# Tidying of bookkeeping names, an unused semaphore and argument, and conditional expressions in the two-layer trunk kernel

A Trainium2 kernel in raw Bass, reviewed for correctness before it was run.

## The reference

~~~python
import math
import jax, jax.numpy as jnp
from jax import lax
import numpy as np
D_MODEL = 1024
BATCH = 1
SEQ = 256
DEPTH = 2
MEM_LEN = 256
A_HEADS = 4
A_HEAD_DIM = 64
A_WIDTH = A_HEADS * A_HEAD_DIM
CHUNK = 128
MLA_HEADS = 8
MLA_NOPE = 64
MLA_ROPE = 32
MLA_V = 64
Q_LORA = 256
KV_LORA = 128
MLA_WIDTH = MLA_HEADS * MLA_V
Q_BLOCK = 128
ROPE_BASE = 10000.0
C_WIDTH = 256
CONV_W = 3
D_WIDTH = 256
POOL_WINDOWS = (2, 4, 8, 16)
D_GROUP = D_WIDTH // len(POOL_WINDOWS)
MIX_WIDTH = A_WIDTH + MLA_WIDTH + C_WIDTH + D_WIDTH
P_A = 2 * A_WIDTH
P_B = Q_LORA + KV_LORA + MLA_ROPE
P_C = 3 * C_WIDTH
P_D = D_WIDTH
P_IN = P_A + P_B + P_C + P_D
X_HEADS = 4
X_HEAD_DIM = D_MODEL // X_HEADS
N_EXPERTS = 16
N_GROUPS = 4
EXPERTS_PER_GROUP = N_EXPERTS // N_GROUPS
TOP_K = 2
D_FF_EXPERT = 256
ALPHA = (2 * DEPTH) ** 0.25
BETA = (8 * DEPTH) ** -0.25
EPS = 1e-6
kernel_name = "hybrid_headgroup_deepnorm_moe_trunk"
def layer_norm(x, g, b):
    xf = x.astype(jnp.float32)
    mu = jnp.mean(xf, -1, keepdims=True)
    var = jnp.mean(jnp.square(xf - mu), -1, keepdims=True)
    y = (xf - mu) * lax.rsqrt(var + EPS)
    return (y * g.astype(jnp.float32) + b.astype(jnp.float32)).astype(x.dtype)
def rms_norm(x, g):
    xf = x.astype(jnp.float32)
    y = xf * lax.rsqrt(jnp.mean(jnp.square(xf), -1, keepdims=True) + EPS)
    return (y * g.astype(jnp.float32)).astype(x.dtype)
def apply_rope(t, cos, sin):
    half = t.shape[-1] // 2
    t1, t2 = t[..., :half], t[..., half:]
    return jnp.concatenate([t1 * cos - t2 * sin, t2 * cos + t1 * sin], axis=-1)
def chunked_spatial_gating(za, v_norm_g, w_s, b_s):
    bsz, s_len, _ = za.shape
    z = jax.nn.gelu(za)
    u, v = jnp.split(z, 2, axis=-1)
    v = rms_norm(v, v_norm_g)
    n_chunks = s_len // CHUNK
    v = v.reshape(bsz, n_chunks, CHUNK, A_HEADS, A_HEAD_DIM)
    causal = jnp.tril(jnp.ones((CHUNK, CHUNK), dtype=bool))
    w = jnp.where(causal[None], w_s, 0)
    mixed = jnp.einsum('hts,bcshd->bcthd', w, v) + b_s.T[None, None, :, :, None]
    return u * mixed.reshape(bsz, s_len, A_WIDTH)
def latent_attention(zb, cos, sin, q_norm_g, w_uq, kv_norm_g, w_ukv):
    bsz, s_len, _ = zb.shape
    c_q = rms_norm(zb[..., :Q_LORA], q_norm_g)
    c_kv = rms_norm(zb[..., Q_LORA:Q_LORA + KV_LORA], kv_norm_g)
    k_rope = apply_rope(zb[..., Q_LORA + KV_LORA:], cos, sin)
    q = (c_q @ w_uq).reshape(bsz, s_len, MLA_HEADS, MLA_NOPE + MLA_ROPE)
    q_nope = q[..., :MLA_NOPE]
    q_rope = apply_rope(q[..., MLA_NOPE:], cos[:, :, None, :], sin[:, :, None, :])
    kv = (c_kv @ w_ukv).reshape(bsz, s_len, MLA_HEADS, MLA_NOPE + MLA_V)
    k_nope, v = kv[..., :MLA_NOPE], kv[..., MLA_NOPE:]
    scale = (MLA_NOPE + MLA_ROPE) ** -0.5
    n_blocks = s_len // Q_BLOCK
    key_idx = jnp.arange(s_len)
    def to_blocks(t):
        return jnp.moveaxis(t.reshape(bsz, n_blocks, Q_BLOCK, *t.shape[2:]), 1, 0)
    def attend(args):
        qn, qr, blk = args
        s = (jnp.einsum('bqhd,bkhd->bhqk', qn, k_nope)
             + jnp.einsum('bqhr,bkr->bhqk', qr, k_rope)).astype(jnp.float32) * scale
        q_idx = blk * Q_BLOCK + jnp.arange(Q_BLOCK)
        s = jnp.where(key_idx[None, :] <= q_idx[:, None], s, -jnp.inf)
        p = jax.nn.softmax(s, axis=-1).astype(v.dtype)
        return jnp.einsum('bhqk,bkhd->bqhd', p, v)
    o = lax.map(attend, (to_blocks(q_nope), to_blocks(q_rope), jnp.arange(n_blocks)))
    return jnp.moveaxis(o, 0, 1).reshape(bsz, s_len, MLA_WIDTH)
def short_gated_conv(zc, conv_w):
    b_gate, c_gate, h = jnp.split(zc, 3, axis=-1)
    y = lax.conv_general_dilated(
        c_gate * h, conv_w[:, None, :], window_strides=(1,), padding=[(CONV_W - 1, 0)],
        dimension_numbers=('NWC', 'WIO', 'NWC'), feature_group_count=C_WIDTH)
    return b_gate * y
def multiscale_pool(zd, pool_w, pool_scale):
    bsz, s_len, _ = zd.shape
    zf = zd.astype(jnp.float32)
    cs = jnp.concatenate([jnp.zeros((bsz, 1, D_WIDTH), jnp.float32), jnp.cumsum(zf, axis=1)], axis=1)
    t1 = jnp.arange(1, s_len + 1)
    outs = []
    for g, w in enumerate(POOL_WINDOWS):
        cs_g = cs[..., g * D_GROUP:(g + 1) * D_GROUP]
        lo = jnp.maximum(t1 - w, 0)
        win_sum = cs_g[:, 1:] - jnp.take(cs_g, lo, axis=1)
        count = jnp.minimum(t1, w).astype(jnp.float32)[None, :, None]
        outs.append(win_sum / count - zf[..., g * D_GROUP:(g + 1) * D_GROUP])
    pooled = jnp.stack(outs, axis=2).astype(zd.dtype)
    y = jnp.einsum('bsgc,gcd->bsgd', pooled, pool_w).reshape(bsz, s_len, D_WIDTH)
    return y * pool_scale
def hybrid_mixer(x, cos, sin, w_in, gmlp_v_norm_g, gmlp_w_s, gmlp_b_s, mla_q_norm_g, mla_w_uq,
                 mla_kv_norm_g, mla_w_ukv, conv_w, pool_w, pool_scale, w_out):
    z = x @ w_in
    za, zb, zc, zd = jnp.split(z, [P_A, P_A + P_B, P_A + P_B + P_C], axis=-1)
    ya = chunked_spatial_gating(za, gmlp_v_norm_g, gmlp_w_s, gmlp_b_s)
    yb = latent_attention(zb, cos, sin, mla_q_norm_g, mla_w_uq, mla_kv_norm_g, mla_w_ukv)
    yc = short_gated_conv(zc, conv_w)
    yd = multiscale_pool(zd, pool_w, pool_scale)
    y = jnp.concatenate([ya, yb, yc, yd], axis=-1)
    return y @ w_out
def memory_cross_attention(x, mem, wq, wk, wv, wo):
    bsz, s_len, _ = x.shape
    q = (x @ wq).reshape(bsz, s_len, X_HEADS, X_HEAD_DIM)
    k = (mem @ wk).reshape(bsz, -1, X_HEADS, X_HEAD_DIM)
    v = (mem @ wv).reshape(bsz, -1, X_HEADS, X_HEAD_DIM)
    s = jnp.einsum('bqhd,bkhd->bhqk', q, k).astype(jnp.float32) * (X_HEAD_DIM ** -0.5)
    p = jax.nn.softmax(s, axis=-1).astype(v.dtype)
    o = jnp.einsum('bhqk,bkhd->bqhd', p, v).reshape(bsz, s_len, D_MODEL)
    return o @ wo
def route_gates(xt, router_w, router_b):
    n_tok = xt.shape[0]
    scores = jax.nn.sigmoid((xt @ router_w).astype(jnp.float32))
    sel = scores + router_b.astype(jnp.float32)
    group_score = jnp.sum(lax.top_k(sel.reshape(n_tok, N_GROUPS, EXPERTS_PER_GROUP), TOP_K)[0], axis=-1)
    best_group = jnp.argmax(group_score, axis=-1)
    in_group = (jnp.arange(N_EXPERTS) // EXPERTS_PER_GROUP)[None, :] == best_group[:, None]
    _, idx = lax.top_k(jnp.where(in_group, sel, -jnp.inf), TOP_K)
    w = jnp.take_along_axis(scores, idx, axis=-1)
    w = w / jnp.sum(w, axis=-1, keepdims=True)
    return jnp.sum(jax.nn.one_hot(idx, N_EXPERTS, dtype=jnp.float32) * w[..., None], axis=1)
def grouped_moe(x, router_w, router_b, w_gate, w_up, w_down):
    bsz, s_len, d = x.shape
    xt = x.reshape(-1, d)
    gates = route_gates(xt, router_w, router_b).astype(x.dtype)
    out = jnp.zeros_like(xt)
    for e in range(N_EXPERTS):
        h = jax.nn.silu(xt @ w_gate[e]) * (xt @ w_up[e])
        out = out + gates[:, e:e + 1] * (h @ w_down[e])
    return out.reshape(bsz, s_len, d)
def setup_inputs(seed: int = 0) -> dict:
    key = jax.random.key(seed)
    keys = iter(jax.random.split(key, 40))
    L = DEPTH
    def nrm(shape, scale):
        return jax.random.normal(next(keys), shape, jnp.float32) * scale
    def gain(shape):
        return 1.0 + 0.05 * jax.random.normal(next(keys), shape, jnp.float32)
    x = nrm((BATCH, SEQ, D_MODEL), 1.0)
    mem = nrm((BATCH, MEM_LEN, D_MODEL), 1.0)
    positions = (jax.random.randint(next(keys), (BATCH, 1), 0, SEQ, dtype=jnp.int32)
                 + jnp.arange(SEQ, dtype=jnp.int32)[None, :])
    return {
        'x': x,
        'mem': mem,
        'positions': positions,
        'w_in': nrm((L, D_MODEL, P_IN), D_MODEL ** -0.5),
        'gmlp_v_norm_g': gain((L, A_WIDTH)),
        'gmlp_w_s': nrm((L, A_HEADS, CHUNK, CHUNK), CHUNK ** -0.5),
        'gmlp_b_s': 1.0 + 0.1 * nrm((L, A_HEADS, CHUNK), 1.0),
        'mla_q_norm_g': gain((L, Q_LORA)),
        'mla_w_uq': nrm((L, Q_LORA, MLA_HEADS * (MLA_NOPE + MLA_ROPE)), Q_LORA ** -0.5),
        'mla_kv_norm_g': gain((L, KV_LORA)),
        'mla_w_ukv': nrm((L, KV_LORA, MLA_HEADS * (MLA_NOPE + MLA_V)), KV_LORA ** -0.5),
        'conv_w': nrm((L, CONV_W, C_WIDTH), CONV_W ** -0.5),
        'pool_w': nrm((L, len(POOL_WINDOWS), D_GROUP, D_GROUP), D_GROUP ** -0.5),
        'pool_scale': gain((L, D_WIDTH)),
        'w_out': nrm((L, MIX_WIDTH, D_MODEL), BETA * MIX_WIDTH ** -0.5),
        'ln1_g': gain((L, D_MODEL)),
        'ln1_b': nrm((L, D_MODEL), 0.02),
        'xattn_wq': nrm((L, D_MODEL, D_MODEL), D_MODEL ** -0.5),
        'xattn_wk': nrm((L, D_MODEL, D_MODEL), D_MODEL ** -0.5),
        'xattn_wv': nrm((L, D_MODEL, D_MODEL), BETA * D_MODEL ** -0.5),
        'xattn_wo': nrm((L, D_MODEL, D_MODEL), BETA * D_MODEL ** -0.5),
        'ln2_g': gain((L, D_MODEL)),
        'ln2_b': nrm((L, D_MODEL), 0.02),
        'router_w': nrm((D_MODEL, N_EXPERTS), D_MODEL ** -0.5),
        'router_b': nrm((N_EXPERTS,), 0.01),
        'moe_w_gate': nrm((L, N_EXPERTS, D_MODEL, D_FF_EXPERT), D_MODEL ** -0.5),
        'moe_w_up': nrm((L, N_EXPERTS, D_MODEL, D_FF_EXPERT), D_MODEL ** -0.5),
        'moe_w_down': nrm((L, N_EXPERTS, D_FF_EXPERT, D_MODEL), BETA * D_FF_EXPERT ** -0.5),
        'ln3_g': gain((L, D_MODEL)),
        'ln3_b': nrm((L, D_MODEL), 0.02),
    }
def reference(x, mem, positions, w_in, gmlp_v_norm_g, gmlp_w_s, gmlp_b_s, mla_q_norm_g, mla_w_uq,
              mla_kv_norm_g, mla_w_ukv, conv_w, pool_w, pool_scale, w_out, ln1_g, ln1_b,
              xattn_wq, xattn_wk, xattn_wv, xattn_wo, ln2_g, ln2_b, router_w, router_b,
              moe_w_gate, moe_w_up, moe_w_down, ln3_g, ln3_b):
    inv_freq = ROPE_BASE ** (-jnp.arange(0, MLA_ROPE, 2, dtype=jnp.float32) / MLA_ROPE)
    ang = positions.astype(jnp.float32)[..., None] * inv_freq
    cos = jnp.cos(ang).astype(x.dtype)
    sin = jnp.sin(ang).astype(x.dtype)
    for l in range(DEPTH):
        h = hybrid_mixer(x, cos, sin, w_in[l], gmlp_v_norm_g[l], gmlp_w_s[l], gmlp_b_s[l],
                         mla_q_norm_g[l], mla_w_uq[l], mla_kv_norm_g[l], mla_w_ukv[l],
                         conv_w[l], pool_w[l], pool_scale[l], w_out[l])
        x = layer_norm(ALPHA * x + h, ln1_g[l], ln1_b[l])
        h = memory_cross_attention(x, mem, xattn_wq[l], xattn_wk[l], xattn_wv[l], xattn_wo[l])
        x = layer_norm(ALPHA * x + h, ln2_g[l], ln2_b[l])
        h = grouped_moe(x, router_w, router_b, moe_w_gate[l], moe_w_up[l], moe_w_down[l])
        x = layer_norm(ALPHA * x + h, ln3_g[l], ln3_b[l])
    return x
_drawn_inputs = setup_inputs
def setup_inputs(seed=0):
    import zlib
    import numpy as np
    out = dict(_drawn_inputs(seed))
    spreads = {}
    factors = {'gmlp_v_norm_g': 3.59, 'mla_q_norm_g': 6.28, 'mla_kv_norm_g': 5.335}
    for name, (base, spread) in spreads.items():
        noise = np.random.default_rng([zlib.crc32(name.encode()), seed]).standard_normal(out[name].shape)
        drawn = base * np.exp(spread * noise) if base else spread * noise
        out[name] = __import__('jax').numpy.asarray(drawn.astype(out[name].dtype))
    for name, factor in factors.items():
        out[name] = (out[name] * factor).astype(out[name].dtype)
    return out
~~~

## The kernel before

This version passed the check below.

Parts that the change does not touch are left out, as marked.

~~~python
from contextlib import ExitStack
import numpy as np
import concourse.bass as bass
from concourse import mybir
F32 = mybir.dt.float32
F32R = mybir.dt.float32r
BF16 = mybir.dt.bfloat16
I32 = mybir.dt.int32
ALU = mybir.AluOpType
ACT = mybir.ActivationFunctionType
AX_X = mybir.AxisListType.X
P = 128
CHUNK = 128
A_HEADS, A_DIM = 4, 64
MLA_HEADS, NOPE, ROPE, MLA_V = 8, 64, 32, 64
ROPE_BASE = 10000.0
POOL_WINDOWS = (2, 4, 8, 16)
PAD = max(POOL_WINDOWS)
CONV_W = 3
X_HEADS = 4
N_GROUPS, PER_GROUP = 4, 4
EPS = 1e-6
MLA_SCALE = float(NOPE + ROPE) ** -0.5
GELU_CUBIC = 0.044715
GELU_SCALE = float(np.sqrt(2.0 / np.pi))
MASKED = -1e30
TWO_PI = 2.0 * np.pi
TURN_HI = float(np.float32(6.28125))
TURN_MID = float(np.float32(np.round((TWO_PI - 6.28125) * 2.0**21) / 2.0**21))
TURN_LO = float(np.float32(TWO_PI - TURN_HI - TURN_MID))
ROUND_MAGIC = 1.5 * 2.0**23
PI_BELOW = 3.1415925
RAW_SLOTS = 6
SPLIT_SLOTS = 2
IN_UNITS = ["cq", "ckv", "v", "u", "b", "c", "h", "d"]
U_K = len(IN_UNITS)
K_EARLY = 3
U_OUT = U_K + K_EARLY
OUT_CHUNKS = [(6, 2), (0, 2), (8, 2), (2, 2), (4, 1), (5, 1)]
U_K_LATE = U_OUT + len(OUT_CHUNKS)
K_UNITS = [U_K, U_K + 1, U_K + 2, U_K_LATE]
U_V = U_K_LATE + 1
U_Q = U_V + 4
U_O = U_Q + 4
U_MOE = U_O + 4
# ... lines 46 to 63 left out
    jobs += [(f"xc{i}", "dve") for i in range(4)]
    jobs += [("rt0", "act"), ("rt1", "act")]
    jobs += [(f"gb{i}", "act") for i in range(8)]
    return jobs
def hybrid_trunk_kernel(nc, x, mem, positions, w_in, gmlp_v_norm_g, gmlp_w_s, gmlp_b_s, mla_q_norm_g,
                        mla_w_uq, mla_kv_norm_g, mla_w_ukv, conv_w, pool_w, pool_scale, w_out, ln1_g,
                        ln1_b, xattn_wq, xattn_wk, xattn_wv, xattn_wo, ln2_g, ln2_b, router_w, router_b,
                        moe_w_gate, moe_w_up, moe_w_down, ln3_g, ln3_b, rope_freq, rope_sign, pool_inv, pair_order, out):
    _, SEQ, D = x.shape
    DEPTH = w_in.shape[0]
    E = router_w.shape[1]
    T = SEQ // P
    DC = D // P
    MIX = w_out.shape[1]
    YC = MIX // P
    FF = moe_w_gate.shape[3]
    QL = mla_w_uq.shape[1]
    ALPHA = float((2 * DEPTH) ** 0.25)
    assert T == 2 and DC == 8 and YC == 10 and FF == 256 and E == 16 and QL == 256
    UNITS = U_MOE + 3 * E
    JOBS = ring_jobs()
    MISC = len(JOBS)
    while MISC % 4:
        raise AssertionError(f"{MISC} ring jobs: the banks must come round with the layer")
    INDEX = {name: i for i, (name, _) in enumerate(JOBS)}
    unit_jobs = set(IN_UNITS) | {f"xk{i}" for i in range(4)} | {f"xq{i}" for i in range(4)}
    ACT_LAYER = sum(by == "act" for _, by in JOBS)
    DVE_LAYER = sum(by == "dve" for _, by in JOBS) + 2 * E
    MISC_LAYER = sum(n not in unit_jobs for n, _ in JOBS)
    PRO = 1
    def emptied(name, l):
        i = INDEX[name]
        by = JOBS[i][1]
        n = sum(b == by for _, b in JOBS[:i + 1])
        return (l * ACT_LAYER + n) if by == "act" else (l * DVE_LAYER + n + PRO)
    def misc_done(name, l):
        return l * MISC_LAYER + sum(n not in unit_jobs for n, _ in JOBS[:INDEX[name] + 1]) + PRO
    def used(u, l):
        return l * UNITS + (u + 1 + SPLIT_SLOTS)
    def split(u, l):
        return l * UNITS + (u + 1 + RAW_SLOTS)
    with ExitStack() as ctx:
        def sb(name, shape, dt=F32):
            return ctx.enter_context(nc.sbuf_tensor(name, shape, dt))
        def sem(name):
            return ctx.enter_context(nc.semaphore(name))
# ... lines 110 to 112 left out
        X = sb("X", [P, T, D])
# ... lines 114 to 157 left out
        ARENA = -(-nc.sbuf_base // 32) * 32
# ... lines 159 to 209 left out
        ang = at(2048, 4, SEQ)
        pos_i = at(3072, SEQ)
        rwraw = at(3328, DC, E)
        ring = ctx.enter_context(nc.psum_tensor("ring", [P, 4, 512], F32))
        quad = ctx.enter_context(nc.psum_tensor("quad", [P, 4, 512], F32))
        def bank(name):
            return ring[:, INDEX[name] % 4, :]
        def to_slot(t):
            return (y_hi, y_lo)[t][:, 8:10, :].rearrange("p a b -> p (a b)")
        def gather_bank(pair, r):
            return ring[:, r % (2 if pair else 4), :]
        def bank2(name):
            return bank(name).rearrange("p (a b) -> p a b", a=2)
        raw_full = [sem(f"raw_full{i}") for i in range(RAW_SLOTS)]
        hi_done = sem("hi_done")
        split_done = sem("split_done")
        unit_used = sem("unit_used")
        misc_ready = sem("misc_ready")
        act_emptied = sem("act_emptied")
        dve_emptied = sem("dve_emptied")
        quad_free = sem("quad_free")
        quad_v = sem("quad_v")
        ident_ready = sem("ident_ready")
        sp_passed = sem("sp_passed")
        pe_passed = sem("pe_passed")
        act_passed = sem("act_passed")
        xhi_done = sem("xhi_done")
        start_full = sem("start_full")
        pre_full = sem("pre_full")
        rw_full = sem("rw_full")
        const_full = sem("const_full")
        small_full = sem("small_full")
        ln_full = sem("ln_full")
        ln_read = sem("ln_read")
        ln_var = sem("ln_var")
        ln_rstd = sem("ln_rstd")
        x_ready = sem("x_ready")
        ws_masked = sem("ws_masked")
        sq_ready = sem("sq_ready")
        wuq_ready = sem("wuq_ready")
        ms_ready = sem("ms_ready")
        rs_ready = sem("rs_ready")
        cn_ready = sem("cn_ready")
        vms_ready = sem("vms_ready")
        vrs_ready = sem("vrs_ready")
        gelu_arg = sem("gelu_arg")
        gelu_tanh = sem("gelu_tanh")
        v_ready = sem("v_ready")
        rope_ready = sem("rope_ready")
        max_ready = sem("max_ready")
        probs_ready = sem("probs_ready")
        pooled = sem("pooled")
        y_ready = sem("y_ready")
        mem_full = sem("mem_full")
        quad_ready = sem("quad_ready")
        xmax_ready = sem("xmax_ready")
        xprobs_ready = sem("xprobs_ready")
        gates_ready = sem("gates_ready")
        xn_hi_done = sem("xn_hi_done")
        xn_lo_done = sem("xn_lo_done")
        member_ready = sem("member_ready")
        placed = sem("placed")
        fits_ready = sem("fits_ready")
        slots_ready = sem("slots_ready")
# ... lines 274 to 292 left out
        STEPS = (E - 2) // 2
# ... lines 294 to 306 left out
        KV_COLS = 192
        KV_PIECES = ((slice(0, 160), slice(0, 160)), (slice(160, 176), slice(144, 160)), (slice(176, 192), slice(128, 144)))
# ... lines 309 to 367 left out
        SMALL_LAYER = 16 * 17
# ... lines 369 to 441 left out
        DVE_AHEAD = DVE_LAYER - 2 * E + PRO
        @block.scalar
        def _(act):
            def hi(u, l, n, i=0):
# ... lines 446 to 448 left out
                act.wait_ge(raw_full[u % RAW_SLOTS], turns)
                act.wait_ge(unit_used, used(slot_before(u), l) + (i * 6 if not isinstance(i, int) else 0))
                for a in range(2):
                    s = slice(a * n // 2, (a + 1) * n // 2)
                    nc.scalar.copy(unit_slot(u, 0, n)[:, s], raw[:, u % RAW_SLOTS, s]).then_inc(hi_done, 1)
            def hi_rotary(l):
# ... lines 455 to 460 left out
                act.drain().then_inc(hi_done, 1)
            def move(name, l, dst, src, scale=1.0, unit=None):
                if unit is None:
                    act.wait_ge(misc_ready, misc_done(name, l))
                else:
                    act.wait_ge(unit_used, used(unit, l))
                nc.scalar.activation(dst, src, ACT.Copy, scale=scale).then_inc(act_emptied, 1)
            def x_high(name, l):
                for j in range(4):
# ... lines 470 to 473 left out
            def exps(h, l):
# ... lines 475 to 480 left out
                nc.scalar.activation(probs[:, h % 4, 128:384], p[:, 128:384], ACT.Exp, bias=smax[:, h, 1:2],
                                     accum_out=ssum[:, h, 1:2])
                act.drain().then_inc(act_emptied, 1)
            def probs_t(h, l):
                if h >= 2:
# ... lines 486 to 498 left out
            NORMAL = 2048
            size = {1: DC * 160, U_OUT + 4: D, U_OUT + 5: D}
            with act.Fori(0, DEPTH) as l:
# ... lines 502 to 543 left out
                probs_t(2, l)
                probs_t(3, l)
                exps(6, l)
                exps(7, l)
                keys(1)
                probs_t(4, l)
                probs_t(5, l)
                keys(2)
                ahead(U_OUT)
                probs_t(6, l)
                probs_t(7, l)
                for u in range(U_OUT + 1, U_OUT + len(OUT_CHUNKS)):
                    ahead(u)
                keys(3)
                for i in range(3):
                    ahead(U_V + i)
                x_high("xb", l)
                ahead(U_V + 3)
                for t in range(T):
                    for a in range(2):
                        last = nc.scalar.copy(xv[:, t, 512 * a:512 * a + 512], quad[:, 2 * t + a, :])
                last.then_inc(quad_v, 1)
                for i in range(4):
                    move(f"xq{i}", l, qT[:, 2 * i:2 * i + 2, :], bank2(f"xq{i}"), scale=256.0 ** -0.5, unit=U_Q + i)
                    ahead(U_Q + i)
                for h in range(X_HEADS):
                    act.wait_ge(xmax_ready, l * X_HEADS + (h + 1))
                    for t in range(T):
                        nc.scalar.activation(xprobs[:, h, 256 * t:256 * t + 256],
                                             bank(f"cs{h}")[:, 256 * t:256 * t + 256], ACT.Exp,
                                             bias=smax[:, h, t:t + 1], accum_out=ssum[:, h, t:t + 1])
                    act.drain().then_inc(act_emptied, 1)
                def x_probs_t(h):
                    if h >= 2:
                        act.wait_ge(misc_ready, misc_done(f"cpv{h - 2}", l))
                    move(f"cpt{h}", l, xprobsT[:, h % 2, :], bank(f"cpt{h}"))
                x_probs_t(0)
                for h in range(X_HEADS):
                    if h + 1 < X_HEADS:
                        x_probs_t(h + 1)
                    move(f"cpv{h}", l, qT[:, 2 * h:2 * h + 2, :], bank2(f"cpv{h}"))
                ahead(U_O)
                ahead(U_O + 1)
# ... lines 587 to 592 left out
                nc.scalar.activation(rt[:, 1], bank("rt1")[:, 0:SEQ].rearrange("p (t e) -> p t e", t=T)[:, :, 0:E],
                                     ACT.Exp, scale=-1.0).then_inc(act_emptied, 1)
                for t in range(T):
                    last = nc.scalar.copy(xn_hi[:, t], X[:, t, :].rearrange("p (q c) -> p c q", c=DC))
                last.then_inc(xn_hi_done, 1)
                def tanh(dst, src, g_unit, i=0):
                    act.wait_ge(unit_used, used(g_unit, l) + i)
# ... lines 600 to 602 left out
                with act.If(act.value_load(fits[0:1, 0:1], min_val=0, max_val=1)):
# ... lines 604 to 609 left out
                    def turned_high(k):
                        act.wait_ge(turned, l * E + (k + 1))
                        nc.scalar.copy(y_hi[:, k % 2, :], ring[:, 1, FF:2 * FF]).then_inc(turned_hi, 1)
                    def out_high(g):
                        act.wait_ge(half_out, l * N_GROUPS + (g + 1))
                        for a in range(2):
                            if a:
                                act.wait_ge(unit_used, used(down_unit(PER_GROUP * g + PER_GROUP - 1), l))
                            nc.scalar.copy(y_hi[:, 2 + 2 * a:4 + 2 * a, :],
                                           ring[:, 2 + a, :].rearrange("p (a b) -> p a b", a=2)).then_inc(out_hi, 1)
                    gather_high(0)
                    tanh(s_th[:, 0, :], ring[:, 0, 0:FF], gate_unit(0))
                    act.wait_ge(to_token_done, l + 1)
                    for a in range(2):
                        last = nc.scalar.copy(to_token[:, 2 * a:2 * a + 2, :],
                                              ring[:, 2 + a, :].rearrange("p (a b) -> p a b", a=2))
                    last.then_inc(to_token_moved, 1)
                    for k in range(1, E):
                        if k == E // 2:
# ... lines 629 to 638 left out
                with act.Else():
# ... lines 640 to 643 left out
                    def step(k, i, e):
                        hi(up_unit(k), l, NORMAL, i)
                        act.wait_ge(dve_emptied, l * DVE_LAYER + e * 2 + (DVE_AHEAD + 2 * k - 1))
                        tanh(m_th, ring[:, 2 * (k % 2), :], gate_unit(k), i if isinstance(i, int) else i * 6)
                        hi(up_unit(k) + 1, l, NORMAL, i)
# ... lines 649 to 658 left out
        def _(dve):
            def lo(u, l, n, i=0):
                for a in range(2):
                    c = l * (2 * UNITS) + (2 * u + a + 1)
                    dve.wait_ge(hi_done, c + i * 12 if not isinstance(i, int) else c)
                    s = slice(a * n // 2, (a + 1) * n // 2)
                    last = nc.vector.tensor_tensor(unit_slot(u, 1, n)[:, s], raw[:, u % RAW_SLOTS, s],
                                                   unit_slot(u, 0, n)[:, s].bitcast(F32), ALU.subtract)
                last.then_inc(split_done, 1)
            def lo_rotary(l):
                dve.wait_ge(hi_done, l * (2 * UNITS) + 4)
# ... lines 670 to 674 left out
            def x_low(name, l, n):
                for j in range(4):
# ... lines 677 to 679 left out
                    nc.vector.tensor_tensor(x_lo[s], bank(f"{name}{j}").rearrange("p (a b) -> p a b", a=4),
                                            x_hi[s].bitcast(F32), ALU.subtract).then_inc(dve_emptied, 1)
            def split_y(c, n, src):
                nc.vector.tensor_copy(y_hi[:, c:c + n, :], src)
# ... lines 684 to 708 left out
            def head_norm(h, l):
                dve.wait_ge(act_emptied, emptied(f"s{h}", l))
                nc.vector.reciprocal(srec[:, h, :], ssum[:, h, :])
                dve.drain()
# ... lines 713 to 715 left out
                dve.drain().then_inc(probs_ready, 1)
            def layer_norm(n, l, done, count, meanwhile=(None, None)):
                def add(t):
                    for a in range(2):
# ... lines 720 to 731 left out
                def affine(t):
# ... lines 733 to 738 left out
                    dve.drain().then_inc(x_ready, 1)
                dve.wait_ge(quad_ready, l * 3 + (n + 1))
                add(0)
                stats(0)
# ... lines 743 to 782 left out
            NORMAL = 2048
            size = {1: DC * 160, U_OUT + 4: D, U_OUT + 5: D}
            with dve.Fori(0, DEPTH) as l:
                def split_pair(i):
# ... lines 787 to 790 left out
                    nc.vector.tensor_tensor(y_lo[:, 2 + i, :], src, y_hi[:, 2 + i, :].bitcast(F32), ALU.subtract)
                    dve.drain().then_inc(dve_emptied, 1)
                    dve.drain().then_inc(y_ready, 1)
                def ahead(u):
# ... lines 795 to 901 left out
                W = PAD + SEQ
# ... lines 903 to 921 left out
                nc.vector.tensor_tensor(g4, bank2("mix").rearrange("p a (t n) -> p a t n", t=T), bs2, ALU.add)
                dve.drain().then_inc(dve_emptied, 1)
                nc.vector.scalar_tensor_tensor(vz, vz, 0.5, uz, ALU.mult, ALU.mult)
                dve.drain()
# ... lines 926 to 937 left out
                for c in range(2):
                    nc.vector.tensor_scalar(th[:, c, :], bank2("yd")[:, c, :], psc[:, c:c + 1], None, ALU.mult)
                dve.drain().then_inc(dve_emptied, 1)
                split_y(8, 2, th)
                split_pair(2)
# ... lines 943 to 957 left out
                for h in range(X_HEADS):
                    dve.wait_ge(act_emptied, emptied(f"cs{h}", l))
                    nc.vector.reciprocal(srec[:, h, :], ssum[:, h, :])
                    dve.drain()
# ... lines 962 to 965 left out
                for h in range(X_HEADS):
                    dve.wait_ge(act_emptied, emptied(f"cpv{h}", l))
                    split_y(2 * h, 2, qT[:, 2 * h:2 * h + 2, :])
                for i in range(2):
# ... lines 970 to 974 left out
                lo(U_MOE + 2, l, NORMAL)
                dve.wait_ge(act_emptied, emptied("rt1", l))
                score, sel, rank, weight, grp = (rt[:, i] for i in range(1, 6))
                nc.vector.tensor_scalar(score, score, 1.0, None, ALU.add)
# ... lines 979 to 986 left out
                def ranks(v, r, n):
                    N = PER_GROUP
# ... lines 989 to 1036 left out
                with dve.If(dve.value_load(fits[0:1, 0:1], min_val=0, max_val=1)):
# ... lines 1038 to 1044 left out
                    def gated(k):
                        dve.wait_ge(moe_tanh, l * E + (k + 1))
                        nc.vector.scalar_tensor_tensor(s_t[:, k % 2, :], s_th[:, k % 2, :], 1.0, ring[:, 0, 0:FF],
                                                       ALU.add, ALU.mult).then_inc(dve_emptied, 1)
                    def times_up(k):
                        dve.drain()
                        dve.wait_ge(unit_used, used(up_unit(k), l))
                        nc.vector.scalar_tensor_tensor(s_t[:, k % 2, :], s_t[:, k % 2, :], slot_gates[:, k:k + 1],
                                                       ring[:, 1, 0:FF], ALU.mult, ALU.mult).then_inc(dve_emptied, 1)
                    def turned_low(k):
                        dve.wait_ge(turned_hi, l * E + (k + 1))
                        nc.vector.tensor_tensor(y_lo[:, k % 2, :], ring[:, 1, FF:2 * FF], y_hi[:, k % 2, :].bitcast(F32),
                                                ALU.subtract).then_inc(h_ready, 1)
                    def out_low(g):
                        for a in range(2):
                            dve.wait_ge(out_hi, l * 2 * N_GROUPS + (2 * g + a + 1))
                            last = nc.vector.tensor_tensor(y_lo[:, 2 + 2 * a:4 + 2 * a, :],
                                                           ring[:, 2 + a, :].rearrange("p (a b) -> p a b", a=2),
                                                           y_hi[:, 2 + 2 * a:4 + 2 * a, :].bitcast(F32), ALU.subtract)
                        last.then_inc(out_split, 1)
                    gather_low(0)
                    dve.wait_ge(slot_gated, l + 1)
# ... lines 1067 to 1083 left out
                with dve.Else():
                    def hidden(par, gates_of, u, i, e):
                        t = m_t[:, par, :]
                        dve.wait_ge(moe_tanh, l * E + (e + 1))
                        nc.vector.scalar_tensor_tensor(t, m_th, 1.0, ring[:, 2 * par, :], ALU.add,
                                                       ALU.mult).then_inc(dve_emptied, 1)
                        dve.drain()
                        dve.wait_ge(unit_used, used(u, l) + i)
                        nc.vector.tensor_tensor(t, t, ring[:, 2 * par + 1, :], ALU.mult).then_inc(dve_emptied, 1)
                        dve.drain()
                        t2 = t.rearrange("p (a b) -> p a b", a=2)
# ... lines 1095 to 1105 left out
                    def lo_step(k, i):
                        for u in range(up_unit(k), up_unit(k) + 3):
                            lo(u, l, NORMAL, i)
                    dve.wait_ge(act_emptied, emptied("gb7", l))
                    hidden(0, gate_rows(0), up_unit(0), 0, 0)
                    lo_step(1, 0)
                    hidden(1, gate_rows(1), up_unit(1), 0, 1)
                    lo_step(2, 0)
                    hidden(0, gate_rows(2), up_unit(2), 0, 2)
                    lo_step(3, 0)
                    with dve.Fori(1, STEPS) as i:
                        hidden(1, gate_rows(i * 2 + 1), up_unit(3) - 6, i * 6, i * 2 + 1)
                        lo_step(2, i)
                        hidden(0, gate_rows(i * 2 + 2), up_unit(2), i * 6, i * 2 + 2)
                        lo_step(3, i)
                    hidden(1, gate_rows(E - 1), up_unit(E - 1), 0, E - 1)
                    dve.sem_inc(gath_lo, 8)
                    dve.sem_inc(out_split, N_GROUPS)
                layer_norm(2, l, moe_done, l + 1)
        @block.tensor
        def _(pe):
            mm = nc.tensor.matmul
            def free(name, l):
                i = INDEX[name]
                if i >= 4:
                    before = JOBS[i - 4][0]
                    pe.wait_ge(act_emptied if JOBS[i - 4][1] == "act" else dve_emptied, emptied(before, l))
                else:
                    pe.wait_ge(dve_emptied, l * DVE_LAYER + PRO)
                return bank(name)
            def three(out, a_hi, a_lo, b_hi, b_lo, first, last):
                mm(out, a_hi, b_hi, start=first, stop=False)
                mm(out, a_hi, b_lo, start=False, stop=False)
                return mm(out, a_lo, b_hi, start=False, stop=last)
            def unit_views(u, k, n):
                return (unit_slot(u, 0, k * n).rearrange("p (k n) -> p k n", k=k),
                        unit_slot(u, 1, k * n).rearrange("p (k n) -> p k n", k=k))
            def rows_out(out, u, cols, l, n=256):
                h, lw = unit_views(u, DC, n)
                for k in range(DC):
                    r = three(out, cols(h[:, k, :]), cols(lw[:, k, :]), x_hi[:, k, :], x_lo[:, k, :], k == 0, k == DC - 1)
                return r
            def project(name, u, l, wait=True):
                pe.wait_ge(split_done, split(u, l))
                o = free(name, l)
                for c in range(2):
                    r = rows_out(o[:, c * SEQ:(c + 1) * SEQ], u, lambda v: v[:, c * P:(c + 1) * P], l)
                r.then_inc(unit_used, 1)
            def into_quad(a_hi, a_lo, c0, n, u, l, first, last, i=0, values=False):
                pe.wait_ge(split_done, split(u, l) + i)
                h, lw = unit_views(u, n, D)
                for t in range(T):
                    s = slice(t * P, (t + 1) * P)
                    for k in range(n):
                        for a in range(2):
                            r = three(quad[:, 2 * t + a, :], a_hi[:, c0 + k, s], a_lo[:, c0 + k, s],
                                      h[:, k, 512 * a:512 * a + 512], lw[:, k, 512 * a:512 * a + 512],
                                      first and k == 0, last and k == n - 1)
                    if last and t == 0 and not values:
                        r.then_inc(quad_ready, 1)
                r.then_inc(unit_used, 1)
            def transpose_x(name, l, n):
                for j in range(4):
                    t, c0 = j // 2, 4 * (j % 2)
# ... lines 1170 to 1196 left out
            def attend(i, l):
                o = free(f"pv{i}", l)
                pe.wait_ge(act_emptied, emptied(f"pt{2 * i + 1}", l))
                for h in (2 * i, 2 * i + 1):
                    rows = slice(64 * (h % 2), 64 * (h % 2) + 64)
# ... lines 1202 to 1206 left out
            with pe.Fori(0, DEPTH) as l:
                transpose_x("xa", l, 0)
                pe.wait_ge(dve_emptied, emptied("xa3", l))
                project("cq", 0, l)
                pe.wait_ge(split_done, split(1, l))
# ... lines 1212 to 1237 left out
                project("b", 4, l)
                pe.wait_ge(dve_emptied, emptied("rb0", l))
                pe.wait_ge(small_full, l * SMALL_LAYER + SMALL_LAYER)
                def cols(v, off, dims):
# ... lines 1242 to 1250 left out
                HK = NOPE + MLA_V
# ... lines 1252 to 1258 left out
                for t in range(T):
                    o = free(f"vv{t}", l)
                    mm(o, cn[:, 2, t * P:(t + 1) * P], cols(wukv[:], NOPE, [[HK, 8], [1, MLA_V]]), start=True,
                       stop=True).then_inc(misc_ready, 1)
                pe.wait_ge(act_emptied, emptied("vv1", l))
                pe.wait_ge(rope_ready, l + 1)
                scores(0, l)
# ... lines 1266 to 1281 left out
                attend(0, l)
                pe.wait_ge(dve_emptied, emptied("mt3", l))
                project("xk0", K_UNITS[0], l)
                pe.wait_ge(v_ready, l + 1)
                pe.wait_ge(act_emptied, emptied("wst", l))
                o = free("mix", l)
                for h in range(A_HEADS):
# ... lines 1289 to 1311 left out
                    c0, n = OUT_CHUNKS[i]
                    pe.wait_ge(y_ready, l * 11 + need)
                    into_quad(y_hi, y_lo, c0, n, U_OUT + i, l, i == 0, i == len(OUT_CHUNKS) - 1)
                out_unit(0, 1)
                attend(2, l)
                probs_t(6, l)
                probs_t(7, l)
                out_unit(1, 3)
                attend(3, l)
                out_unit(2, 5)
                out_unit(3, 5)
                out_unit(4, 6)
                out_unit(5, 7)
                project("xk3", K_UNITS[3], l)
                pe.wait_ge(quad_free, l * (3 * T) + T)
                for i in range(4):
                    into_quad(x_hi, x_lo, 2 * i, 2, U_V + i, l, i == 0, i == 3, values=True)
                transpose_x("xb", l, 1)
                pe.wait_ge(dve_emptied, emptied("xb3", l))
                for i in range(4):
                    project(f"xq{i}", U_Q + i, l)
                pe.wait_ge(quad_v, l + 1)
                for h in range(X_HEADS):
                    o = free(f"cs{h}", l)
                    pe.wait_ge(act_emptied, emptied(f"xq{h}", l))
                    for t in range(T):
                        for c in range(2):
                            r = mm(o[:, t * 256:(t + 1) * 256], qT[:, 2 * h + c, t * P:(t + 1) * P], kT[:, 2 * h + c, :],
                                   start=c == 0, stop=c == 1)
                    r.then_inc(misc_ready, 1)
                def x_probs_t(h):
                    pe.wait_ge(xprobs_ready, l * X_HEADS + (h + 1))
                    o = free(f"cpt{h}", l)
                    for m in range(2):
                        for t in range(T):
                            c = 256 * m + 128 * t
                            r = nc.tensor.transpose(o[:, c:c + P], xprobs[:, h, 256 * t + 128 * m:256 * t + 128 * m + P],
                                                    ident[:])
                    r.then_inc(misc_ready, 1)
                x_probs_t(0)
                for h in range(X_HEADS):
                    if h + 1 < X_HEADS:
                        x_probs_t(h + 1)
                    o = free(f"cpv{h}", l)
                    pe.wait_ge(act_emptied, emptied(f"cpt{h}", l))
                    for c in range(2):
                        for m in range(2):
# ... lines 1359 to 1364 left out
                transpose_x("xc", l, 2)
                pe.wait_ge(dve_emptied, emptied("xc3", l))
                o = free("rt0", l)
                for k in range(DC):
# ... lines 1369 to 1371 left out
                o = free("rt1", l)
                pe.wait_ge(act_emptied, emptied("rt0", l))
                for t in range(T):
                    r = nc.tensor.transpose(o[:, t * P:(t + 1) * P], logitsT[:, t * P:(t + 1) * P], ident[:])
# ... lines 1376 to 1383 left out
                mm(counts[:, 8:12], every, member[0], start=True, stop=False)
                mm(counts[:, 8:12], every, member[1], start=False, stop=True).then_inc(placed, 1)
                pe.wait_ge(fits_ready, l + 1)
                pe.sem_inc(pe_passed, 1)
                with pe.If(pe.value_load(fits[0:1, 0:1], min_val=0, max_val=1)):
                    pe.sem_inc(misc_ready, 8)
                    def gather(pair):
                        for r in range(4):
                            if r < 2 and pair:
                                pe.wait_ge(dve_emptied, l * DVE_LAYER + (DVE_AHEAD + E - 1 + r))
                            elif pair:
                                pe.wait_ge(gath_lo, l * 8 + (4 * pair + r - 1))
                            for c in range(2):
                                o = gather_bank(pair, r)[:, c * 2 * P:(c + 1) * 2 * P]
                                for t in range(T):
                                    sl = (y_hi, y_lo)[t][:, 8 + pair, :]
                                    mm(o, xn_hi[:, t, 2 * r + c, :], sl, start=t == 0, stop=False)
                                    last = mm(o, xn_lo[:, t, 2 * r + c, :], sl, start=False, stop=t == T - 1)
                            last.then_inc(gathered, 1)
                    def project_slots(b, u, g):
                        pe.wait_ge(split_done, split(u, l))
# ... lines 1405 to 1410 left out
                    def turn(k):
                        pe.wait_ge(dve_emptied, l * DVE_LAYER + (DVE_AHEAD + 2 * (k + 1)))
                        for c in range(2):
                            r = nc.tensor.transpose(ring[:, 1, FF + c * P:FF + (c + 1) * P],
# ... lines 1415 to 1419 left out
                        if k % PER_GROUP == 0 and k:
                            pe.wait_ge(out_split, l * N_GROUPS + k // PER_GROUP)
                        h, lw = unit_views(down_unit(k), 2, D)
                        for a in range(2):
                            for c in range(2):
                                s = slice(c * P, (c + 1) * P)
                                r = three(ring[:, 2 + a, :], y_hi[:, k % 2, s], y_lo[:, k % 2, s],
                                          h[:, c, 512 * a:512 * a + 512], lw[:, c, 512 * a:512 * a + 512],
                                          k % PER_GROUP == 0 and c == 0, k % PER_GROUP == PER_GROUP - 1 and c == 1)
                            if k % PER_GROUP == PER_GROUP - 1 and a == 0:
                                r.then_inc(half_out, 1)
                        r.then_inc(unit_used, 1)
                    def scatter(g):
                        pe.wait_ge(out_split, l * N_GROUPS + (g + 1))
                        for t in range(T):
                            for a in range(2):
                                for i, y in enumerate((y_hi, y_lo)):
                                    r = mm(quad[:, 2 * t + a, :], to_token[:, g, t * P:(t + 1) * P],
                                           y[:, 2 + 2 * a:4 + 2 * a, :].rearrange("p a b -> p (a b)"),
                                           start=g == 0 and i == 0, stop=g == N_GROUPS - 1 and i == 1)
                            if g == N_GROUPS - 1 and t == 0:
                                r.then_inc(quad_ready, 1) if a == 1 else None
                        return r
                    def to_token_turns():
                        for g in range(N_GROUPS):
                            for t in range(T):
                                c = (g % 2) * SEQ + t * P
                                r = nc.tensor.transpose(ring[:, 2 + g // 2, c:c + P],
                                                        to_slot(t)[:, g * P:(g + 1) * P].bitcast(F32), ident[:])
                        r.then_inc(to_token_done, 1)
                    pe.wait_ge(slots_ready, l * 2 + 1)
                    pe.wait_ge(xn_lo_done, l + 1)
                    gather(0)
                    pe.wait_ge(gates_ready, l + 1)
                    pe.wait_ge(slots_ready, l * 2 + 2)
                    pe.wait_ge(quad_free, l * (3 * T) + 2 * T)
                    for g in range(N_GROUPS):
                        for t in range(T):
                            r = mm(quad[:, 0, 4 * g:4 * g + 4], to_slot(t)[:, g * P:(g + 1) * P].bitcast(F32),
                                   gates[:, t, 4 * g:4 * g + 4], start=t == 0, stop=t == T - 1)
                    r.then_inc(slot_gated, 1)
                    pe.wait_ge(gath_lo, l * 8 + 4)
                    for k in range(E):
# ... lines 1463 to 1465 left out
                        elif k:
                            pe.wait_ge(dve_emptied, l * DVE_LAYER + (DVE_AHEAD + 2 * k - 1))
                        project_slots(0, gate_unit(k), k // PER_GROUP)
                        if k:
# ... lines 1470 to 1485 left out
                with pe.Else():
# ... lines 1487 to 1495 left out
                    def moe_in(b, u, i):
# ... lines 1497 to 1499 left out
                        r.then_inc(unit_used, 1)
                    def moe_down(par, u, i, e, first=False, last=False):
                        pe.wait_ge(h_ready, l * E + (e + 1))
                        into_quad(y_hi, y_lo, 2 * par, 2, u, l, first, last, i)
                    pe.wait_ge(act_emptied, emptied("gb7", l))
                    for k in range(2):
                        moe_in(2 * k, gate_unit(k), 0)
                        moe_in(2 * k + 1, up_unit(k), 0)
                    pe.wait_ge(quad_free, l * (3 * T) + 2 * T)
                    def step(k, i, e, first=False):
                        pe.wait_ge(dve_emptied, l * DVE_LAYER + e * 2 + (DVE_AHEAD + 2 * k - 2))
                        moe_in(2 * (k % 2), gate_unit(k), i)
                        moe_down(k % 2, down_unit(k - 2), i, e + (k - 2), first=first)
# ... lines 1513 to 1526 left out
_INS = ['x', 'mem', 'positions', 'w_in', 'gmlp_v_norm_g', 'gmlp_w_s', 'gmlp_b_s', 'mla_q_norm_g', 'mla_w_uq',
# ... lines 1528 to 1544 left out
def kernel(**inputs):
# ... lines 1546 to 1550 left out
    for name, a in {**given, **shape_constants()}.items():
        arrays[f"in_{name}"] = a
        args.append(nc.dram_tensor(f"in_{name}", a.shape, mybir.dt.from_np(a.dtype), kind="ExternalInput").ap())
    shape = inputs["x"].shape
    args.append(nc.dram_tensor("out_x", list(shape), F32, kind="ExternalOutput").ap())
# ... lines 1556 to 1559 left out
~~~

## The change

The change cleans up the kernel's synchronisation bookkeeping without altering its schedule. The ring-length check becomes a plain assertion, the semaphore that tells the tensor engine the cross-attention values have left `quad` gets a descriptive name, and a semaphore and an argument that no longer serve any purpose are removed. The bank-release helper unpacks its job record once, and the final scatter signals `quad_ready` without a redundant condition.

~~~diff
--- before.py
+++ after.py
@@ -81,11 +81,9 @@
     ALPHA = float((2 * DEPTH) ** 0.25)
     assert T == 2 and DC == 8 and YC == 10 and FF == 256 and E == 16 and QL == 256
     UNITS = U_MOE + 3 * E
     JOBS = ring_jobs()
-    MISC = len(JOBS)
-    while MISC % 4:
-        raise AssertionError(f"{MISC} ring jobs: the banks must come round with the layer")
+    assert len(JOBS) % 4 == 0, "the banks must come round with the layer"
     INDEX = {name: i for i, (name, _) in enumerate(JOBS)}
     unit_jobs = set(IN_UNITS) | {f"xk{i}" for i in range(4)} | {f"xq{i}" for i in range(4)}
     ACT_LAYER = sum(by == "act" for _, by in JOBS)
     DVE_LAYER = sum(by == "dve" for _, by in JOBS) + 2 * E
@@ -227,9 +225,9 @@
         misc_ready = sem("misc_ready")
         act_emptied = sem("act_emptied")
         dve_emptied = sem("dve_emptied")
         quad_free = sem("quad_free")
-        quad_v = sem("quad_v")
+        values_moved = sem("values_moved")
         ident_ready = sem("ident_ready")
         sp_passed = sem("sp_passed")
         pe_passed = sem("pe_passed")
         act_passed = sem("act_passed")
@@ -248,9 +246,8 @@
         sq_ready = sem("sq_ready")
         wuq_ready = sem("wuq_ready")
         ms_ready = sem("ms_ready")
         rs_ready = sem("rs_ready")
-        cn_ready = sem("cn_ready")
         vms_ready = sem("vms_ready")
         vrs_ready = sem("vrs_ready")
         gelu_arg = sem("gelu_arg")
         gelu_tanh = sem("gelu_tanh")
@@ -561,9 +558,9 @@
                 ahead(U_V + 3)
                 for t in range(T):
                     for a in range(2):
                         last = nc.scalar.copy(xv[:, t, 512 * a:512 * a + 512], quad[:, 2 * t + a, :])
-                last.then_inc(quad_v, 1)
+                last.then_inc(values_moved, 1)
                 for i in range(4):
                     move(f"xq{i}", l, qT[:, 2 * i:2 * i + 2, :], bank2(f"xq{i}"), scale=256.0 ** -0.5, unit=U_Q + i)
                     ahead(U_Q + i)
                 for h in range(X_HEADS):
@@ -1127,10 +1124,10 @@
             mm = nc.tensor.matmul
             def free(name, l):
                 i = INDEX[name]
                 if i >= 4:
-                    before = JOBS[i - 4][0]
-                    pe.wait_ge(act_emptied if JOBS[i - 4][1] == "act" else dve_emptied, emptied(before, l))
+                    last, by = JOBS[i - 4]
+                    pe.wait_ge(act_emptied if by == "act" else dve_emptied, emptied(last, l))
                 else:
                     pe.wait_ge(dve_emptied, l * DVE_LAYER + PRO)
                 return bank(name)
             def three(out, a_hi, a_lo, b_hi, b_lo, first, last):
@@ -1144,9 +1141,9 @@
                 h, lw = unit_views(u, DC, n)
                 for k in range(DC):
                     r = three(out, cols(h[:, k, :]), cols(lw[:, k, :]), x_hi[:, k, :], x_lo[:, k, :], k == 0, k == DC - 1)
                 return r
-            def project(name, u, l, wait=True):
+            def project(name, u, l):
                 pe.wait_ge(split_done, split(u, l))
                 o = free(name, l)
                 for c in range(2):
                     r = rows_out(o[:, c * SEQ:(c + 1) * SEQ], u, lambda v: v[:, c * P:(c + 1) * P], l)
@@ -1329,9 +1326,9 @@
                 transpose_x("xb", l, 1)
                 pe.wait_ge(dve_emptied, emptied("xb3", l))
                 for i in range(4):
                     project(f"xq{i}", U_Q + i, l)
-                pe.wait_ge(quad_v, l + 1)
+                pe.wait_ge(values_moved, l + 1)
                 for h in range(X_HEADS):
                     o = free(f"cs{h}", l)
                     pe.wait_ge(act_emptied, emptied(f"xq{h}", l))
                     for t in range(T):
@@ -1437,9 +1434,9 @@
                                     r = mm(quad[:, 2 * t + a, :], to_token[:, g, t * P:(t + 1) * P],
                                            y[:, 2 + 2 * a:4 + 2 * a, :].rearrange("p a b -> p (a b)"),
                                            start=g == 0 and i == 0, stop=g == N_GROUPS - 1 and i == 1)
                             if g == N_GROUPS - 1 and t == 0:
-                                r.then_inc(quad_ready, 1) if a == 1 else None
+                                r.then_inc(quad_ready, 1)
                         return r
                     def to_token_turns():
                         for g in range(N_GROUPS):
                             for t in range(T):
~~~

## The check

The check is the build for the chip, then a run in the instruction-level simulator with its race detector on. The run must end, and the outputs must be finite and agree with the reference within bounds. The ways it can end:

A. it passes
B. a data race: two accesses to the same memory (SBUF, PSUM or DRAM) that nothing orders, a PSUM bank conflict among them
C. a semaphore race: a wait that different increments can meet, or an increment or clear that is not ordered with a wait and can change what the wait sees
D. deadlock or hang: instructions wait on each other for ever, whether the build finds the cycle, the simulator stops, or the run times out
E. NaN or inf turns up in an output or on the way
F. wrong values: finite, but they differ from the reference by more than the check allows
G. a read of memory that was never written or still holds another tile's data, or an access out of bounds
H. the build refuses the kernel: no space, an operand or instruction that the hardware rules do not allow, or a check of the builder such as low-precision accumulation
I. the chip stops the program with an error

## The review, before the run

The edit touches six places. The only one that sits on an instruction's semaphore update by condition is in `scatter`, so it comes first.

**`quad_ready` in `scatter`.** The old line was `r.then_inc(quad_ready, 1) if a == 1 else None`, and the condition is now gone. If the line were inside `for a in range(2)`, this would give two increments and release `layer_norm` one bank early. It is not inside. `if g == N_GROUPS - 1 and t == 0:` is indented level with `for a in range(2):`, so it runs once per `t`, after the inner loop has left `a` at 1. `r` is then the `y_lo` matmul into `quad[:, 1, :]`, as before.

There is still one increment from this path per layer. With one each from the last `U_OUT` unit and the last `U_O` unit (`if last and t == 0 and not values`), that makes three per layer. `dve.wait_ge(quad_ready, l * 3 + (n + 1))` asks for 1, 2, 3 and then 4, 5, 6. The `pe.Else` path signals through `into_quad` and is unchanged.

**`quad_v` to `values_moved`.** The creation, the increment and the wait are all renamed. ScalarE copies four `quad` banks to `xv` and increments on the last copy. TensorE waits with `pe.wait_ge(values_moved, l + 1)`, once per layer, for 1 and then 2. That wait still precedes the `cs` scores, the `cpv` products that read `xv`, and the `U_O` units that overwrite `quad`. ScalarE completes in order, so the last copy covers the other three.

**`free`.** `last, by = JOBS[i - 4]` unpacks the same `(name, engine)` pair that was indexed before. The semaphore choice and `emptied(last, l)` give the same values. `last` and `by` are locals of `free`, so they cannot disturb the `last` parameter of `three` or `into_quad`, nor the `last` in `gather`. Jobs 0 to 3 keep the wait on `l * DVE_LAYER + PRO`. Bank rotation by `INDEX[name] % 4` is untouched.

**Ring length.** The old `while MISC % 4` loop could only raise or fall through. The assertion tests the same length, and `ring_jobs` is not edited, so it holds as it did before. `MISC_LAYER` is computed separately from `JOBS`, and no shown line reads `MISC` any more.

**`project`.** The body never read `wait`; it always waits on `split_done` and then calls `free`. Every shown call passes three positional arguments, for example `project("xk3", K_UNITS[3], l)`. A `wait=` keyword in an omitted call would raise a TypeError at build.

**`cn_ready`.** No shown line increments it or waits on it. In the shown tensor-engine code, the products that read `cn` come after `pe.wait_ge(dve_emptied, emptied("rb0", l))`. If the semaphore had no user, removing it takes away no ordering. Later semaphores may get different numbers, but the code uses handles throughout and counts cumulatively across `Fori`, so numbers do not matter.

**Memory and numerics.** No tile, slice, PSUM bank, DMA, dtype, start or stop flag, or arithmetic expression changes. The written bits of PSUM, the initialisation of SBUF and the accumulation order are therefore those of the passing version. Apart from one possibly renumbered semaphore set, the emitted streams should be identical.

**Least trusted place.** The removed names `MISC`, `quad_v`, `cn_ready` and `wait` could still appear in omitted lines. Such a leftover would be a Python error while the kernel is built, not a race. All shown uses were converted, and `cn_ready` and `wait` look like dead residue in the earlier version, so this is a small risk. A second increment or a missing increment was the other suspicion, and the indentation in `scatter` closes it.

Chances: A 95%, B 0.5%, C 0.5%, D 1%, E 0.3%, F 0.5%, G 0.3%, H 1.7%, I 0.2%.

Forecast: A

## The result

The version passed the check.

## An earlier try

An earlier version of this change deadlocked:

~~~text
DeadlockException: Deadlock detected!
simulate(): machine quiescent with 10 timeline(s) still parked — deadlock:
  core 0 I-127: parked on SemWait { wait: SyncWait { sync_type: semaphore, id: 107, ant_name: Some("split_done"), wait_mode: sem_ge_reg, wait_value: None, wait_reg: Some("SP_tmp_124") }, receive_overhead_ns: 0 }
  core 0 I-3456: parked on SemWait { wait: SyncWait { sync_type: semaphore, id: 146, ant_name: Some("quad_ready"), wait_mode: sem_ge_reg, wait_value: None, wait_reg: Some("DVE_tmp_3453") }, receive_overhead_ns: 7 }
  core 0 I-3457: parked on DeviceAcquire { device: Engine { engine: DVE, component: WAIT_STAGE }, role: OTHER, parts: DeviceParts { mask: 65535, mode: 0 } }
  core 0 I-3458: parked on DeviceAcquire { device: Engine { engine: DVE, component: WAIT_STAGE }, role: OTHER, parts: DeviceParts { mask: 65535, mode: 0 } }
  core 0 I-536: parked on SemWait { wait: SyncWait { sync_type: semaphore, id: 126, ant_name: Some("ln_var"), wait_mode: sem_ge_imm, wait_value: Some(5), wait_reg: None }, receive_overhead_ns: 35 }
[cut]
~~~

From that version to this one:

~~~diff
--- before.py
+++ after.py
@@ -241,19 +241,18 @@
         ln_read = sem("ln_read")
         ln_var = sem("ln_var")
         ln_rstd = sem("ln_rstd")
         x_ready = sem("x_ready")
         ws_masked = sem("ws_masked")
         sq_ready = sem("sq_ready")
         wuq_ready = sem("wuq_ready")
         ms_ready = sem("ms_ready")
         rs_ready = sem("rs_ready")
-        cn_ready = sem("cn_ready")
         vms_ready = sem("vms_ready")
         vrs_ready = sem("vrs_ready")
         gelu_arg = sem("gelu_arg")
         gelu_tanh = sem("gelu_tanh")
         v_ready = sem("v_ready")
         rope_ready = sem("rope_ready")
         max_ready = sem("max_ready")
         probs_ready = sem("probs_ready")
         pooled = sem("pooled")
@@ -1429,20 +1428,20 @@
                         r.then_inc(unit_used, 1)
                     def scatter(g):
                         pe.wait_ge(out_split, l * N_GROUPS + (g + 1))
                         for t in range(T):
                             for a in range(2):
                                 for i, y in enumerate((y_hi, y_lo)):
                                     r = mm(quad[:, 2 * t + a, :], to_token[:, g, t * P:(t + 1) * P],
                                            y[:, 2 + 2 * a:4 + 2 * a, :].rearrange("p a b -> p (a b)"),
                                            start=g == 0 and i == 0, stop=g == N_GROUPS - 1 and i == 1)
-                        if g == N_GROUPS - 1 and t == 0:
-                            r.then_inc(quad_ready, 1)
+                            if g == N_GROUPS - 1 and t == 0:
+                                r.then_inc(quad_ready, 1)
                         return r
                     def to_token_turns():
                         for g in range(N_GROUPS):
                             for t in range(T):
                                 c = (g % 2) * SEQ + t * P
                                 r = nc.tensor.transpose(ring[:, 2 + g // 2, c:c + P],
                                                         to_slot(t)[:, g * P:(g + 1) * P].bitcast(F32), ident[:])
                         r.then_inc(to_token_done, 1)
                     pe.wait_ge(slots_ready, l * 2 + 1)
~~~

## Why

The risky edit is the `quad_ready` signal in `scatter`, and the earlier try decides it.

**The signal as it now stands.** `if g == N_GROUPS - 1 and t == 0:` sits inside `for t in range(T):` and after `for a in range(2):`. When `g` is 3 it is evaluated with `t` equal to 0 and then 1, and fires once. At that point `r` is the last matmul of the inner loops for token tile 0: bank `quad[:, 1, :]`, `a` = 1, operand `y_lo`.

The old tail `if a == 1 else None` always held there, because a finished `for a in range(2)` leaves `a` at 1. Dropping it changes nothing.

The increment is attached to the matmul itself. The Trainium skill, page "PSUM — Partial Sum Buffer", says matmuls complete in program order and that an increment on the producing instruction fires on its completion. So it covers `quad` banks 0 and 1, which hold token tile 0.

**One level too far out.** The earlier try had the same `if` level with `for t`. There `t` has already been left at 1, so `t == 0` is never true and `scatter` never signals.

In code order, TensorE's `scatter` lies in its `If` branch. VectorE's `layer_norm(2, l, moe_done, l + 1)` is the last line of its loop body, after its own `If`/`Else`. It begins with `dve.wait_ge(quad_ready, l * 3 + (n + 1))`, which asks for 3 in the first layer. The two other norms account for two increments (the call behind one of them is in left-out lines), so in a layer that takes the `If` branch VectorE waits for one more that no printed instruction issues. This is a missing increment, not a cycle.

The dump agrees: a timeline with a `DVE_tmp` register is parked on `quad_ready`. Another, with an `SP_tmp` register, is parked on `split_done`, which VectorE raises in `lo` and cannot raise while stuck. A third is parked on `ln_var`; the lines that raise it are left out.

The only other difference between the two versions is the removal of `cn_ready`. The repaired indentation is therefore what turned the hang into a pass.

**One level too far in (not run).** Inside `for a`, the signal would fire twice in each layer that takes the `If` branch. The wait for 3 could then pass after bank 0, while bank 1 was still being written. After such a layer the count would run at least one ahead.

**The branch taken.** The `Else` path signals through `into_quad`, and none of its printed lines calls `scatter`. A hang caused by `scatter` therefore implies that the check's data took the `If` path in at least one layer. Whether the `Else` path ran at all is not shown.

**The renamed semaphore.** `values_moved` is created, raised by `last.then_inc(values_moved, 1)` after four `quad` copies, and awaited as `pe.wait_ge(values_moved, l + 1)`. A use missed by the rename would, when reached, have been a Python name error during the build, and the build succeeded.

**Removed names.** `MISC`, `cn_ready` and the argument `wait` have no user in the printed code. The pass shows that none was reached during the build and run. That also closes the review's worry about left-out lines.

**`free`.** `last, by = JOBS[i - 4]` reads the same pair as before. Both are locals, so semaphore and value match the version that passed. Swapping the two names would have broken the lookup in `emptied`; that was not run.

## On a chip

Nothing shown ran on a chip. By the code, the change alters no operand, flag or order of instructions, apart from a possible renumbering of semaphores, so what a simulator pass leaves open, such as real timing, is what it left open for the version before.

## The review in hindsight

The forecast was right. The deciding step was reading the indentation: "It is not inside", with the condition "indented level with `for a in range(2):`, so it runs once per `t`". The counts of 1, 2, 3 and then 4, 5, 6 against the wait closed the matter.

Two small flaws remain. The review worked out only the slip one level inward, which gives two increments. The slip one level outward, where `t` stays at 1 and the signal vanishes, is covered only by the general phrase "a missing increment", yet that is the one that happened in the earlier try. The review also states the increment from the last `U_O` unit as a fact, although the call that makes it is in left-out lines; the pass is consistent with it.

## What to carry to other kernels

When a semaphore increment under a loop-variable condition is rewritten, check which loop body it stands in and what value each loop variable holds there. A Python variable keeps its last value after its loop, so `t == 0` one level too far out is never true when the loop makes more than one trip, as here with `T` equal to 2. Then count the increments per trip against the wait: the earlier try lost one increment per layer on the `If` path, and its dump shows other timelines parked on different semaphores as well.
